# A change to a kernel

A Trainium2 kernel in Tile. Each change is traced through the code before it is run; then its result is given, and at the end why.

## The inputs

From the reference program:

~~~python
D_MODEL = 1024
BATCH = 1
SEQ = 256
DEPTH = 2
CHUNK = 64
N_META = 16
CONV_WIDTH = 31
POOL_WINDOWS = (2, 4, 8, 16)
N_POOL_GROUPS = len(POOL_WINDOWS)
POOL_GROUP = D_MODEL // N_POOL_GROUPS
D_FF = 2816
N_EXPERTS = 8
TOP_K = 2
D_FF_EXPERT = 3584
N_MIX_A = (DEPTH + 1) // 2
N_MIX_B = DEPTH // 2
N_DENSE = (DEPTH + 1) // 2
N_MOE = DEPTH // 2
RMS_EPS = 1e-6
LN_EPS = 1e-5
kernel_name = "hybrid_conv_pool_moe_encoder"
_drawn_inputs = setup_inputs
def setup_inputs(seed: int = 0) -> dict:
    key = jax.random.key(seed)
    ks = iter(jax.random.split(key, 32))
    D = D_MODEL
    def nrm(shape, fan_in):
        return jax.random.normal(next(ks), shape, jnp.float32) * (fan_in ** -0.5)
    def gain(shape):
        return 1.0 + 0.05 * jax.random.normal(next(ks), shape, jnp.float32)
    def bias(shape):
        return 0.02 * jax.random.normal(next(ks), shape, jnp.float32)
    return {
        "x": jax.random.normal(next(ks), (BATCH, SEQ, D), jnp.float32),
        "meta_tokens": jax.random.normal(next(ks), (N_META, D), jnp.float32),
        "conv_w_pw1": nrm((N_MIX_A, D, 2 * D), D),
        "conv_b_pw1": bias((N_MIX_A, 2 * D)),
        "conv_w_dw": nrm((N_MIX_A, CONV_WIDTH, D), CONV_WIDTH),
        "conv_b_dw": bias((N_MIX_A, D)),
        "conv_ln_g": gain((N_MIX_A, D)),
        "conv_ln_b": bias((N_MIX_A, D)),
        "conv_w_pw2": nrm((N_MIX_A, D, D), D),
        "conv_b_pw2": bias((N_MIX_A, D)),
        "pool_w_group": nrm((N_MIX_B, N_POOL_GROUPS, POOL_GROUP, POOL_GROUP), POOL_GROUP),
        "pool_scale": gain((N_MIX_B, D)),
        "ffn_w_gate": nrm((N_DENSE, D, D_FF), D),
        "ffn_w_up": nrm((N_DENSE, D, D_FF), D),
        "ffn_w_down": nrm((N_DENSE, D_FF, D), D_FF),
        "moe_w_router": nrm((N_MOE, D, N_EXPERTS), D),
        "moe_w_gate": nrm((N_MOE, N_EXPERTS, D, D_FF_EXPERT), D),
        "moe_w_up": nrm((N_MOE, N_EXPERTS, D, D_FF_EXPERT), D),
        "moe_w_down": nrm((N_MOE, N_EXPERTS, D_FF_EXPERT, D), D_FF_EXPERT),
        "mix_norm_g": gain((DEPTH, D)),
        "ffn_norm_g": gain((DEPTH, D)),
        "final_norm_g": gain((D,)),
    }
def setup_inputs(seed=0):
    import zlib
    import numpy as np
    out = dict(_drawn_inputs(seed))
    spreads = {}
    factors = {'conv_ln_b': 3.159}
    for name, (base, spread) in spreads.items():
        noise = np.random.default_rng([zlib.crc32(name.encode()), seed]).standard_normal(out[name].shape)
        drawn = base * np.exp(spread * noise) if base else spread * noise
        out[name] = __import__('jax').numpy.asarray(drawn.astype(out[name].dtype))
    for name, factor in factors.items():
        out[name] = (out[name] * factor).astype(out[name].dtype)
    return out
~~~

## The kernel

This version passes the check below. Parts that the changes do not touch are left out, as marked.

~~~python
import numpy as np
import concourse.bass as bass
import concourse.tile as tile
from concourse import mybir
F32 = mybir.dt.float32
F32R = mybir.dt.float32r
BF16 = mybir.dt.bfloat16
I32 = mybir.dt.int32
U32 = mybir.dt.uint32
AF = mybir.ActivationFunctionType
OP = mybir.AluOpType
PSUM = bass.MemoryType.PSUM
D = 1024
SEQ = 256
META = 16
T = SEQ + META
KC = D // 128
# ... lines 18 to 21 left out
NE = 8
# ... lines 23 to 26 left out
LN_EPS = 1e-5
RAW, RAW_BUFS, MORE_RAW = 2048, 10, (3, 2)
UNIT, W_BUFS = 1024, 4
FIRST_AHEAD, NORM_AFTER, INTERLEAVED = 3, 3, 4
WARM = [18, 18, 16, 14, 20, 48, 106]
PE_TAPS = ((4, 14), (5, TAPS), (6, TAPS), (7, TAPS))
# ... lines 33 to 39 stand in the diff
POOL_AFTER = (2, 4, 6, 7)
COLS = {}
_o = 0
for _n, _w in (("b_pw1", 16), ("w_dw", KC * TAPS), ("b_dw", KC), ("ln_g", KC), ("ln_b", KC),
               ("b_pw2", KC), ("mix_g0", KC), ("mix_g1", KC), ("ffn_g0", KC), ("ffn_g1", KC),
               ("pool_scale", KC), ("w_router", KC * NE)):
    COLS[_n] = slice(_o, _o + _w)
    _o += _w
NSMALL = _o
class Weights:
    def __init__(self, nc, raw_pool, hi_pool, lo_pool, tiles):
        self.nc, self.raw_pool, self.hi_pool, self.lo_pool = nc, raw_pool, hi_pool, lo_pool
        self.tiles, self.units = tiles, []
        for i, (_, sizes, *plain) in enumerate(tiles):
            s = 0
            for j, n in enumerate(sizes):
                self.units.append((i, s, n, j in (plain[0] if plain else ())))
# ... lines 57 to 63 stand in the diff
            self.held = pool
            return
        src, sizes, *_ = self.tiles[self.loaded]
        src = src() if callable(src) else src
        pool = pool or self.raw_pool
        t = pool.tile([128, RAW], F32, name="raw")
        s = 0
        if self.loaded == len(self.tiles) - 1:
            parts = [(n, None) for n in sizes]
        for n, behind in parts or [(sum(sizes), None)]:
            self.nc.sync.dma_start(t[:, s:s + n], src[:, s:s + n])
            if behind:
                behind()
            s += n
        self.raw[self.loaded], self.home[self.loaded] = t, pool
        self.loaded += 1
    def hi(self, upto=None):
        end = len(self.units) if upto is None else min(upto, len(self.units))
        while self.n_hi < end:
            i, s, n, plain = self.units[self.n_hi]
            if not plain and self.room >= self.ahead:
                break
            self.room += not plain
            if plain:
                self.done[self.n_hi] = (self.raw[i][:, s:s + n],)
            else:
                hi = self.hi_pool.tile([128, UNIT], F32R, name="w_hi")
                lo = self.lo_pool.tile([128, UNIT], F32R, name="w_lo")
                self.nc.scalar.copy(hi[:, :n], self.raw[i][:, s:s + n])
                self.done[self.n_hi] = (hi[:, :n], lo[:, :n])
            self.n_hi += 1
    def first(self, n_units, width):
        for j in range(n_units):
# ... lines 97 to 100 left out
            for c in range(0, n, width):
                yield self.raw[i][:, s + c:s + c + width], hi[:, c:c + width], lo[:, c:c + width]
        self.n_hi = self.n_lo = self.room = n_units
        del self.raw[0]
        self.load(self.home[0])
    def lo(self):
        while self.n_lo < self.n_hi:
            i, s, n, plain = self.units[self.n_lo]
            if not plain:
                hi, lo = self.done[self.n_lo]
                self.nc.vector.tensor_sub(lo, self.raw[i][:, s:s + n], hi.bitcast(F32))
            self.n_lo += 1
            if not plain:
                self.read(i)
    def read(self, i):
# ... lines 116 to 122 stand in the diff
            self.load(p)
    def scratch(self):
        return self.held.tile([128, RAW], F32, name="raw")
    def next(self):
        self.used += 1
        assert self.used <= self.n_lo
        return self.done.pop(self.used - 1)
    def release(self, n=1):
        for _ in range(n):
            i, *_, plain = self.units[self.freed]
            self.freed += 1
            if plain:
                self.read(i)
            else:
                self.room -= 1
        self.hi()
def body(tc, xT, w_pw1, w_pw2, w_gu, w_dn, w_pool, m_gate, m_up, m_down, small, moe_g,
# ... lines 140 to 143 left out
    PE, ACT, DVE, POOL = nc.tensor, nc.scalar, nc.vector, nc.gpsimd
    ctx = ExitStack()
    def pool(stack, name, bufs=1, **kw):
        return stack.enter_context(tc.tile_pool(name=name, bufs=bufs, reuse_waits="tile", **kw))
    ctx.enter_context(tc.manual_schedule())
    consts = pool(ctx, "consts")
    raw_pool = pool(ctx, "raw", RAW_BUFS)
    hi_pool = pool(ctx, "whi", W_BUFS)
    lo_pool = pool(ctx, "wlo", W_BUFS)
# ... lines 153 to 166 left out
    tiles = []
# ... lines 168 to 183 left out
    expert_at = {}
# ... lines 185 to 197 left out
    W = Weights(nc, raw_pool, hi_pool, lo_pool, tiles)
    load_x(0)
    W.load(parts=[(256, lambda k=k: load_x(k)) for k in (2, 4, 6)] +
           [(256, None), (512, None), (512, None)])
    W.load(parts=[(1024, None)] * 2)
# ... lines 203 to 205 left out
    POOL.iota(diff, pattern=[[1, SEQ]], base=0, channel_multiplier=-1,
              allow_small_or_imprecise_dtypes=True)
    diff_m = dconsts.tile([META, META], F32)
    POOL.iota(diff_m, pattern=[[1, META]], base=META, channel_multiplier=-1,
              allow_small_or_imprecise_dtypes=True)
    slots = consts.tile([128, 128], F32)
    POOL.iota(slots, pattern=[[1, 128]], base=1, channel_multiplier=0,
              allow_small_or_imprecise_dtypes=True)
# ... lines 214 to 226 left out
    ident = iw[0][:, :128]
# ... lines 228 to 233 left out
    twice = consts.tile([128, SMALL_CAP], F32)
# ... lines 235 to 237 left out
    g1 = consts.tile([128, KC], F32)
    def table(func):
        ACT.activation(spare, eps[:, 0:1], func)
    def rsqrt(dst, ms, e, scratch, n, p=128, beside=None):
        ev = RMS_EPS if e == 0 else LN_EPS
        s = scratch.tile([p, n], F32, name="rs_s", bufs=1)
        ACT.activation(s, ms, AF.Sqrt, bias=eps[:p, e:e + 1])
        if beside:
            beside()
        r0 = scratch.tile([p, n], F32, name="rs_r", bufs=1)
        DVE.reciprocal(r0, s)
        t1 = scratch.tile([p, n], F32, name="rs_t", bufs=1)
        DVE.scalar_tensor_tensor(t1, r0, -0.5, r0, op0=OP.mult, op1=OP.mult)
        DVE.scalar_tensor_tensor(t1, ms, ev, t1, op0=OP.add, op1=OP.mult)
        DVE.scalar_tensor_tensor(dst, t1, 1.5, r0, op0=OP.add, op1=OP.mult)
# ... lines 253 to 256 left out
        PE.matmul(ps, lhsT=w[0], rhs=x[0], start=first, stop=False)
        PE.matmul(ps, lhsT=w[0], rhs=x[1], start=False, stop=False)
        PE.matmul(ps, lhsT=w[1], rhs=x[0], start=False, stop=last)
# ... lines 260 to 274 left out
        ps = psum.tile([128, T], F32, name="mm")
# ... lines 276 to 283 left out
    def square(src, **kw):
        sq = tmp.tile([128, T], F32, name="sq", bufs=3)
# ... lines 286 to 293 left out
        PE.matmul(ps, lhsT=mean, rhs=x, start=(n == 0), stop=(n == KC - 1))
    with ExitStack() as cs:
# ... lines 296 to 305 left out
        for (raw, hi, lo), k in zip(W.first(2, 256), range(0, 2 * KC, 2)):
# ... lines 307 to 363 left out
        waiting, n_glu = [], [0]
        def evacuate(ps):
            waiting.append(ps)
# ... lines 367 to 387 left out
        W.ahead = FIRST_AHEAD
# ... lines 389 to 414 left out
        while diags:
# ... lines 416 to 436 left out
            if ABOUT in done and not cm:
                cm.append(pstat.tile([128, T], F32, name="cm"))
# ... lines 439 to 480 left out
        ws = [blocks(W.next(), KC) for _ in range(4)]
# ... lines 482 to 518 left out
    with ExitStack() as cs:
# ... lines 520 to 549 left out
        def pool_products(g, between=None):
            wh, wl = blocks(W.next(), 2)
            ps = [ppool.tile([128, 256], F32, name="pt") for _ in range(2)]
            ps.append(ppool.tile([META, 256], F32, name="pm", bufs=1))
# ... lines 554 to 563 left out
        for s in range(2):
# ... lines 565 to 571 left out
            for m in range(KC):
# ... lines 573 to 585 left out
                if s == 1:
                    g = col("mix_g1", m)
                    if last:
                        sq = square(h[:, m])
# ... lines 590 to 605 left out
        scratch = psum.tile([128, T], F32, name="mm")[:, :128]
# ... lines 607 to 610 left out
        yh, yl = (t.rearrange("p k t -> p (k t)")[:, :2 * D].rearrange("p (b d) -> p b d", b=2)
                  for t in (xh, xl))
        def weigh(g, src):
            d = slice(g * 256, g * 256 + 256)
            for b in range(2):
                r, hi, lo = rst[:, b:b + 1], yh[:, b, d], yl[:, b, d]
                ACT.activation(hi, src[b], AF.Copy, scale=r)
                DVE.scalar_tensor_tensor(lo, src[b], r, hi.bitcast(F32), op0=OP.mult,
                                         op1=OP.subtract)
# ... lines 620 to 629 left out
    xth = res.tile([128, 2, D], F32R, name="xth", bufs=1)
    xtl = res.tile([128, 2, D], F32R, name="xtl", bufs=1)
    rc = res.tile([128, 2, NE], F32, name="rc")
    posm = res.tile([128, 2, NE], F32, name="posm")
    posq = res.tile([128, 2, NE], F32, name="posq")
    rcq = res.tile([128, 2, NE, 3], F32, name="rcq")
    facts = res.tile([128, NE, 3], F32, name="facts")
    at = res.tile([128, NE], I32, name="at")
# ... lines 638 to 641 left out
    ids_i = res.tile([128, NE - 1], I32, name="ids_i")
    cnt_i = res.tile([128, 1], I32, name="cnt_i")
    rt = pool(ctx, "rt")
    with ExitStack() as cs:
# ... lines 646 to 689 left out
        def token_squares(i):
            src = feature_part(i)[0]
            to = src if i < 2 else feature_part(1)[0]
# ... lines 693 to 733 left out
        for t in range(2):
            ps = pp[:, t * NE:t * NE + NE]
            PE.matmul(ps, lhsT=upto, rhs=sel[:, t], start=True, stop=(t == 0))
            if t:
                PE.matmul(ps, lhsT=ones, rhs=sel[:, 0], start=False, stop=True)
        DVE.tensor_mul(posm, pp[:, :2 * NE].rearrange("p (t e) -> p t e", t=2), sel)
        token_squares(1)
        pc = tr[0][:, 0, 512 - NE:]
        for t in range(2):
            PE.matmul(pc, lhsT=ones, rhs=sel[:, t], start=(t == 0), stop=(t == 1))
# ... lines 744 to 749 left out
    def factors_of_tokens(beside):
# ... lines 751 to 753 left out
        DVE.tensor_scalar(mst, mst, 1.0 / D, None, op0=OP.mult)
        rsqrt(rst, mst, 0, rt, 2, beside=beside)
# ... lines 756 to 758 left out
        DVE.tensor_mul(dl, dl, rst)
        ACT.activation(ex, dl, AF.Exp)
    n_rest = NE - 1
    X = mybir.AxisListType.X
    def squares_of(scratch, i, n):
        t = scratch[:, 64 + 64 * i:64 + 64 * i + n * n_rest ** 2]
# ... lines 765 to 771 stand in the diff
        DVE.tensor_tensor(cmp, key[:, None, 1:].to_broadcast(shape),
                          key[:, 1:, None].to_broadcast(shape), op=OP.is_ge)
        DVE.reduce_sum(place, cmp, axis=X)
        DVE.memset(place_of[:, 0:1], 0.0)
        DVE.tensor_copy(place_of[:, 1:], place)
        DVE.tensor_tensor(hot, place[:, None, :].to_broadcast(shape),
                          slots[:, :n_rest, None].to_broadcast(shape), op=OP.is_equal)
# ... lines 779 to 784 stand in the diff
                          op0=OP.add)
        DVE.reduce_max(most, counts, axis=X)
        DVE.tensor_copy(cnt_i, most)
    def by_place(dst, src, scratch):
        shape = [128, 2, n_rest, n_rest]
        hot, t = squares_of(scratch, 0, 1), squares_of(scratch, 1, 2)
        DVE.tensor_tensor(t, src[:, :, None, 1:].to_broadcast(shape), hot.to_broadcast(shape),
                          op=OP.mult)
        DVE.reduce_sum(dst[:, :, 1:], t, axis=X)
        DVE.tensor_copy(dst[:, :, 0:1], src[:, :, 0:1])
    def of_tokens():
        for t in range(2):
            DVE.tensor_copy(rcq[:, t, :, 0], rst[:, t:t + 1].to_broadcast([128, NE]))
            DVE.tensor_copy(rcq[:, t, :, 1], token[:, t:t + 1].to_broadcast([128, NE]))
    wt = rt.tile([128, 2, 2], F32, name="wt")
    def weights_of_tokens(scratch):
        den = rt.tile([128, 2], F32, name="den")
        DVE.tensor_scalar(den, ex, 1.0, None, op0=OP.add)
        DVE.reciprocal(wt[:, :, 0], den)
        DVE.tensor_mul(wt[:, :, 1], wt[:, :, 0], ex)
        for t in range(2):
            DVE.tensor_scalar(rc[:, t], oh[:, t, 0], wt[:, t, 0:1], None, op0=OP.mult)
            DVE.scalar_tensor_tensor(rc[:, t], oh[:, t, 1], wt[:, t, 1:2], rc[:, t],
                                     op0=OP.mult, op1=OP.add)
        by_place(rcq[:, :, :, 2], rc, scratch)
    def rows_of_tokens(scratch):
        small, room = (scratch[:, i * NE:(i + 1) * NE] for i in range(2))
        has, row = (scratch[:, 32 + 16 * i:48 + 16 * i].rearrange("p (t e) -> p t e", t=2)
                    for i in range(2))
        t4, t4b = (scratch[:, 64 + 32 * i:96 + 32 * i].rearrange("p (t k e) -> p t k e", t=2, k=2)
                   for i in range(2))
        r4, m4 = (scratch[:, 128 + 4 * i:132 + 4 * i].rearrange("p (t k) -> p t k", t=2)
                  for i in range(2))
        s2, s4 = [128, 2, NE], [128, 2, 2, NE]
        DVE.tensor_scalar(small, place_of, float(BIG), None, op0=OP.is_ge)
        DVE.tensor_scalar(room, small, float(SMALL_CAP - CAP), float(CAP), op0=OP.mult, op1=OP.add)
        DVE.tensor_tensor(has, posm, room[:, None].to_broadcast(s2), op=OP.is_le)
        DVE.tensor_tensor(room, room, place_of, op=OP.mult)
        DVE.scalar_tensor_tensor(room, small, float(BIG * (CAP - SMALL_CAP) - CAP), room,
                                 op0=OP.mult, op1=OP.add)
        DVE.scalar_tensor_tensor(row, posm, -1.0, room[:, None].to_broadcast(s2),
                                 op0=OP.add, op1=OP.add)
        DVE.tensor_scalar(small, place_of, float(BIG - 1), None, op0=OP.not_equal)
        DVE.tensor_tensor(has, has, small[:, None].to_broadcast(s2), op=OP.mult)
        DVE.tensor_tensor(t4, oh, has[:, :, None].to_broadcast(s4), op=OP.mult)
        DVE.reduce_sum(m4, t4, axis=X)
        DVE.tensor_tensor(t4b, t4, row[:, :, None].to_broadcast(s4), op=OP.mult)
        DVE.reduce_sum(r4, t4b, axis=X)
        DVE.tensor_copy(rows_at, r4)
        DVE.tensor_mul(share, wt, m4)
    dense.close()
# ... lines 836 to 843 stand in the diff
            if width < 128:
                to = to.rearrange("p (a s) -> p a s", s=width)
                slot = slot[:, None].to_broadcast([128, 128 // width, width])
            if base:
                DVE.tensor_scalar(to, slot, float(base), own, op0=OP.add, op1=OP.is_equal)
            else:
                DVE.tensor_scalar(to, slot, own, None, op0=OP.is_equal)
    def gathered(ps, P, kk, width):
        for i in range(2):
            n = 0
            for x in (xth, xtl):
                for t in range(2):
                    PE.matmul(ps[:, i * width:(i + 1) * width],
# ... lines 857 to 862 stand in the diff
            PE.transpose(ps[:, i * n:(i + 1) * n], rows[:n, (kk + i) * 128:(kk + i + 1) * 128],
                         ident[:n, :n])
        src = ps[:, :2 * n].rearrange("p (i n) -> p i n", i=2)
        ACT.copy(x[:, :, :n], src)
        if not plain:
            DVE.tensor_sub(x[:, :, n:], src, x[:, :, :n].bitcast(F32))
    class Expert:
        def __init__(self, q, ws, pm):
            self.q, self.ws, self.pm, self.small = q, ws, pm, q >= BIG
            self.of, self.width = ("s", SMALL_CAP) if self.small else ("b", CAP)
            self.r, self.c = facts[:, q, 0:1], facts[:, q, 2:3]
            self.x = {}
        def tile(self, shape, dtype, name, bufs=1):
            return self.ws.tile(shape, dtype, name=name + self.of, bufs=bufs)
        def chunk(self, kk):
            n = self.width
            plain = kk == PLAIN_AT and not self.small
            self.x[kk] = self.tile(*(([128, 2, n], F32) if plain else ([128, 2, 2 * n], F32R)),
                                   "x%d" % kk)
            return self.x[kk], plain
        def assign(self, pos):
            self.P = self.ws.tile([128, 2, 128], F32R, name="P", bufs=2)
            assign(self.P, self.q, 0, self.width, pos)
        def features(self, kk, bank):
            x, plain = self.chunk(kk)
            n = self.width
            gathered(bank, self.P, kk, n)
            for i in range(2):
                g, src = g1[:, kk + i:kk + i + 1], bank[:, i * n:(i + 1) * n]
                ACT.activation(x[:, i, :n], src, AF.Copy, scale=g)
            if not plain:
                for i in range(2):
# ... lines 895 to 913 stand in the diff
        def factored_sums(self):
            self.sums = self.tile([128, SMALL_CAP], F32, "sums")
            DVE.tensor_scalar(self.sums, twice, self.r, None, op0=OP.mult)
        def back(self):
            ps = self.pm.tile([128, 512], F32, name="m")
            for t in range(2):
                PE.transpose(ps[:, t * 128:(t + 1) * 128], self.P[:, t].bitcast(F32), ident)
            last_PT.append(self.tile([128, 256], F32R, "PT"))
            ACT.copy(last_PT[0], ps[:, :256])
    last_PT, own_rows, fetched_rows = [], [], []
    dram = pool(ctx, "rows", space=bass.MemoryType.DRAM)
    x_rows = dram.tile([SEQ, D], F32, name="x_rows")
    y_rows = dram.tile([(BIG - 1) * CAP + (NE - BIG) * SMALL_CAP, D], F32, name="y_rows")
    def keep_rows(py, q, small):
        to, n = own_rows[q % 2], SMALL_CAP if small else CAP
        start = (BIG - 1) * CAP + (q - BIG) * n if small else q * n
        def keep(s):
            dst = to[:n, s * 512:(s + 1) * 512]
# ... lines 932 to 934 left out
        return [lambda: keep(0), lambda: keep(1), lambda: None,
                lambda: nc.scalar.dma_start(y_rows[start:start + n], to[:n])]
    def scatter(py, c, PT, pm, ws):
        y = {}
        def weigh(s, names=("yh", "yl")):
            yh, yl = y[s] = [ws.tile([128, 512], F32R, name=n, bufs=1) for n in names]
            ACT.activation(yh, py[s], AF.Copy, scale=c)
            DVE.scalar_tensor_tensor(yl, py[s], c, yh.bitcast(F32), op0=OP.mult,
                                     op1=OP.subtract)
        def rows(ps, s, ts=(0, 1)):
# ... lines 945 to 949 left out
    with ExitStack() as cs:
        ws = pool(cs, "mw", 2)
        pm = pool(cs, "mpm", 2, space=PSUM)
# ... lines 953 to 955 left out
        side = []
# ... lines 957 to 965 left out
        def project(ps, x, small, mid=None, behind=()):
# ... lines 967 to 999 left out
        def flip_small(gu, e):
            n = SMALL_CAP
            ps = pm.tile([128, 512], F32, name="m")
            for a, t in enumerate(gu):
                for j in range(4):
                    c = (a * 4 + j) * n
                    PE.matmul(ps[:, c:c + n], lhsT=t[:, j * 128:(j + 1) * 128], rhs=e.sums,
                              start=True, stop=True)
            v = ws.tile([128, 4 * n], F32, name="v", tag="ut", bufs=1)
            ACT.activation(v, ps[:, :4 * n], AF.Silu)
            DVE.tensor_mul(v, ps[:, 4 * n:], v)
            t = ws.tile([128, 4, 2 * n], F32R, name="hs", tag="hh", bufs=1)
            split(t[:, :, :n], t[:, :, n:], v.rearrange("p (j c) -> p j c", j=4))
            return t
        def down(py, hT, small, f, mid=None):
            for i in range(8):
                s, j = divmod(i, 4)
                if j % 2 == 0:
                    wh, wl = blocks(W.next(), 2)
                a, *b = [hT[:, j]] if small else flipped(hT, j)
                ps = py[s]
                first, last = f == 0 and j == 0, f == FT - 1 and j == 3
                PE.matmul(ps, lhsT=a, rhs=wh[:, j % 2], start=first, stop=False)
                if b:
                    PE.matmul(ps, lhsT=b[0], rhs=wh[:, j % 2], start=False, stop=False)
                PE.matmul(ps, lhsT=a, rhs=wl[:, j % 2], start=False, stop=last)
                if j % 2:
# ... lines 1027 to 1043 stand in the diff
            def products(ps, xs, src, first, last):
                t = w[:, n_w[0] % 2]
                n_w[0] += 1
                nc.sync.dma_start(t, src)
                for i, a in enumerate(xs):
                    PE.matmul(ps, lhsT=a, rhs=t, start=first and i == 0,
                              stop=last and i == len(xs) - 1)
# ... lines 1051 to 1072 stand in the diff
                        DVE.scalar_tensor_tensor(ht, pu, cr[:, 0:1], ht, op0=OP.mult, op1=OP.mult)
                        flip(ht, hT)
                        for s in range(2):
                            for j in range(4):
                                products(py[s], [t.bitcast(F32) for t in flipped(hT, j)],
                                         tile_of(m_down, q, f, s)[:, j * 512:(j + 1) * 512],
                                         f == 0 and j == 0, f == FT - 1 and j == 3)
                    ps = pm.tile([128, 512], F32, name="m")
                    for t in range(2):
                        PE.transpose(ps[:, t * 128:(t + 1) * 128], P[:, t].bitcast(F32), ident)
# ... lines 1083 to 1094 stand in the diff
        def all_features():
            token_lo(2)
            banks = [p.tile([128, 512], F32, name=n) for p, n in (
                (pm, "m"), (pm, "m"), (pg_pool, "pg"), (pu_pool, "pu"))]
            for kk, bank in zip((0, 6, 2, 4), banks):
                experts[0].features(kk, bank)
# ... lines 1101 to 1133 stand in the diff
            if last:
                W.ahead = LAST_AHEAD
# ... lines 1136 to 1150 stand in the diff
                        tile = res.tile([128, 2, D], F32, name="rows", tag=tag, bufs=1)
# ... lines 1152 to 1161 stand in the diff
                    kept[t, k] = (fetched_rows, own_rows)[k][t]
                    POOL.indirect_dma_start(
                        out=kept[t, k], out_offset=None, in_=y_rows[:, :],
                        in_offset=bass.IndirectOffsetOnAxis(ap=rows_at[:, t, k:k + 1], axis=0))
                def add_kept(t, k):
                    DVE.scalar_tensor_tensor(yacc[:, t], kept[t, k], share[:, t, k:k + 1],
                                             yacc[:, t], op0=OP.mult, op1=OP.add)
                assert not side
                for t in range(2):
                    for k in range(2):
# ... lines 1172 to 1181 stand in the diff
                new = experts[after_of[n_step]]
                behind = [lambda kk=kk, new=new: new.fetched(kk) for kk in range(0, KC, 2)]
            pg = pg_pool.tile([128, 512], F32, name="pg")
            hT = []
            def turn():
                if prev:
                    t, p = prev[0], prev[1]
                    hT.append(flip_small(t, p) if p.small else flip(t, flip_tiles()))
            project(pg, e.x, e.small, turn)
            W.release()
            if e.small:
                ht = [ws.tile([128, 512], F32, name=n, bufs=1) for n in ("ht", "ut")]
                ACT.copy(ht[0], pg)
                if f == 0:
                    e.factored_sums()
            else:
                ht = ws.tile([128, 512], F32, name="ht", bufs=1)
                ACT.activation(ht, pg, AF.Silu, scale=e.r)
            W.lo()
            pu = pu_pool.tile([128, 512], F32, name="pu")
            behind = project(pu, e.x, e.small, None, behind)
            W.release()
            if e.small:
                ACT.copy(ht[1], pu)
            else:
                DVE.scalar_tensor_tensor(ht, pu, e.r, ht, op0=OP.mult, op1=OP.mult)
            W.lo()
            for piece in behind:
                piece()
            if prev:
                _, p, pf = prev
                if pf == 0:
                    py_of[p.of] = sums(p.of)
                py = py_of[p.of]
                if last:
                    last_T = [[t[:, i] for i in range(2)] for t in [
                        ws.tile([128, 2, 256], F32R, name="last_T", tag="x%db" % k, bufs=1)
                        for k in (0, 2)]]
                down(py, hT[0], p.small, pf, (lambda: flip(ht, last_T)) if last else None)
                if pf == FT - 1:
                    side[:0] = keep_rows(py, p.q, p.small)
            prev = ht, e, f
        assert not side
# ... lines 1225 to 1231 stand in the diff
            sums_of[s] = [p.tile([128, 512], F32, name=n)
                          for p, n in (((pg_pool, "pg"), (pu_pool, "pu")),
                                       ((py_pool, "pys0"), (py_pool, "pys1")))[s]]
            rows(sums_of[s], s)
# ... lines 1236 to 1247 stand in the diff
                    table(AF.Sqrt)
                wh, wl = blocks(W.next(), 2)
                x = [flipped(last_T, j + i) for i in range(2)]
                for i in range(2):
                    for p in range(2):
                        PE.matmul(py[s], lhsT=x[i][p], rhs=wh[:, i], start=False, stop=False)
                if s and j:
                    put(0)
                for i in range(2):
                    PE.matmul(py[s], lhsT=x[i][0], rhs=wl[:, i], start=False,
                              stop=j == 2 and i == 1)
                beside()
            if s:
                add(0, 0)
                add(0, 1)
# ... lines 1263 to 1285 stand in the diff
    chunks = lambda a: c(a.reshape(-1, 128).T)
    x = np.concatenate([i["meta_tokens"], i["x"][0]], axis=0)
    a = {}
    a["xT"] = c(x.reshape(T, KC, 128).transpose(2, 1, 0))
    w = i["conv_w_pw1"][0].reshape(KC, 128, 2, KC, 128)
# ... lines 1291 to 1293 left out
    w = np.stack([i["ffn_w_gate"][0], i["ffn_w_up"][0]], axis=1).reshape(KC, 128, 2, FC, 128)
# ... lines 1295 to 1312 left out
    a["small"] = c(np.concatenate([parts[n] for n in COLS], axis=1))
    a["moe_g"] = c(i["ffn_norm_g"][1])
# ... lines 1315 to 1328 left out
~~~

## The check

Each version is built for the chip and then run in the instruction-level simulator with its race detector on. The run must end, and the outputs must be finite and agree with the reference within bounds. A version can fail by a data race, a semaphore race, a deadlock, NaN or inf, wrong values, a read of memory that it has not written, or a refusal by the build. The simulator fills memory that was never written with NaN and refuses most reads of bytes that still belong to an earlier tile. Tile gives a tile its slot at its first write; tiles of one tag take their slots in the order in which the code first writes them, while other ready work may be reordered; a deadlock over slots is found when the kernel is built. The race detector takes semaphore waits and drains, with what follows from them, as order. Queue order serves between TensorE's matmuls and transposes, except in the row-tile case below; on another engine it does not order a compute instruction's write after an earlier compute instruction's read, whatever the distance. It also counts as data races, when nothing orders them, two engines on one PSUM bank and 32-partition quadrant, reads included; two matmuls from different row tiles of one tiling mode into one bank and quadrant; and two Pool instructions in which different Q7 cores both read or both write the same 16 partitions, the cores being counted from each operand's start partition. A wait on an engine's compute instruction covers its earlier compute instructions. Most reads of SBUF or PSUM bytes last written under another tensor's name are refused, padding included.

## Change 1, to the kernel above

~~~diff
--- before.py
+++ after.py
@@ -33,7 +33,7 @@
 DG, SOONER, SUMS_LAG = 8, 12, 2
 ABOUT = 5
 LINE = 16
-ALONE, SUMS_FROM, QUIET = 6, 3, 3
+ALONE, IDS_AT, COUNT_AT, SUMS_FROM, QUIET = 6, 1, 2, 4, 3
 PLAIN_AT = 6
 BIG, CAP, SMALL_CAP = 5, 128, 64
 LAST_AHEAD, LAST_FLIP, LAST_TABLE = 3, 3, (0, 2)
@@ -57,7 +57,7 @@
                 s += n
         self.left = [len(sizes) for _, sizes, *_ in tiles]
         self.raw, self.home, self.done, self.ahead = {}, {}, {}, W_BUFS
-        self.held, self.room = None, 0
+        self.held, self.once, self.room = None, None, 0
         self.loaded = self.n_hi = self.n_lo = self.used = self.freed = 0
     def load(self, pool=None, parts=None):
         if self.loaded == len(self.tiles):
@@ -116,7 +116,8 @@
         self.left[i] -= 1
         if not self.left[i]:
             del self.raw[i]
-            self.load(self.home[i])
+            if self.home[i] is not self.once:
+                self.load(self.home[i])
     def more(self, pool, stack, i):
         p = pool(stack, "more_raw%d" % i, MORE_RAW[i])
         for _ in range(MORE_RAW[i]):
@@ -765,7 +766,7 @@
         return t.rearrange("p (t q e) -> p t q e", t=n, q=n_rest)
     def places(scratch):
         hot, cmp = (squares_of(scratch, i, 1)[:, 0] for i in range(2))
-        key, place, most = scratch[:, :NE], scratch[:, NE:NE + n_rest], scratch[:, 2 * NE:2 * NE + 1]
+        key, place = scratch[:, :NE], scratch[:, NE:NE + n_rest]
         shape = [128, n_rest, n_rest]
         DVE.scalar_tensor_tensor(key, counts, float(NE), slots[:, :NE], op0=OP.mult,
                                  op1=OP.subtract)
@@ -779,6 +780,10 @@
         DVE.tensor_tensor(cmp, hot, slots[:, None, :n_rest].to_broadcast(shape), op=OP.mult)
         DVE.reduce_sum(place, cmp, axis=X)
         DVE.tensor_copy(ids_i, place)
+    def count_most(scratch):
+        hot, cmp = (squares_of(scratch, i, 1)[:, 0] for i in range(2))
+        most = scratch[:, 0:1]
+        shape = [128, n_rest, n_rest]
         DVE.tensor_tensor(cmp, hot, counts[:, None, 1:].to_broadcast(shape), op=OP.mult)
         DVE.reduce_sum(counts[:, 1:], cmp, axis=X)
         DVE.tensor_scalar(counts[:, BIG:], counts[:, BIG:], float(CAP - SMALL_CAP), None,
@@ -836,8 +841,8 @@
     hs.close()
     cds.close()
     W.more(pool, ctx, 1)
-    yacc = pool(ctx, "yacc").tile([128, 2, D], F32, name="yacc")
-    POOL.memset(yacc, 0.0)
+    W.once = pool(ctx, "once")
+    W.load(W.once)
     def assign(P, q, base, width, pos):
         for t in range(2):
             to, slot, own = P[:, t], slots[:, :width], pos[:, t, q:q + 1]
@@ -857,6 +862,10 @@
                               lhsT=x[:, t, (kk + i) * 128:(kk + i + 1) * 128],
                               rhs=P[:, t, :width], start=(n == 0), stop=(n == 3))
                     n += 1
+    def fetch_rows(rows, q, n):
+        POOL.indirect_dma_start(
+            out=rows[:n], out_offset=None, in_=x_rows[:, :],
+            in_offset=bass.IndirectOffsetOnAxis(ap=at[:n, q:q + 1], axis=0))
     def gathered_rows(x, rows, kk, n, pm, plain):
         ps = pm.tile([128, 512], F32, name="m")
         for i in range(2):
@@ -895,19 +904,17 @@
                     g, src = g1[:, kk + i:kk + i + 1], bank[:, i * n:(i + 1) * n]
                     DVE.scalar_tensor_tensor(x[:, i, n:], src, g, x[:, i, :n].bitcast(F32),
                                              op0=OP.mult, op1=OP.subtract)
-        def factors(self):
-            ps = self.pm.tile([128, 512], F32, name="m")
+        def factors(self, n=3):
+            self.f = self.pm.tile([128, 512], F32, name="m")
             for t in range(2):
-                PE.matmul(ps[:, :3], lhsT=self.P[:, t].bitcast(F32), rhs=rcq[:, t, self.q],
-                          start=(t == 0), stop=(t == 1))
-            DVE.tensor_copy(facts[:, self.q], ps[:, :3])
-            DVE.tensor_copy(at[:, self.q:self.q + 1], ps[:, 1:2])
+                PE.matmul(self.f[:, :n], lhsT=self.P[:, t].bitcast(F32),
+                          rhs=rcq[:, t, self.q, :n], start=(t == 0), stop=(t == 1))
+        def known(self, n=3):
+            DVE.tensor_copy(facts[:, self.q, :n], self.f[:, :n])
+            DVE.tensor_copy(at[:, self.q:self.q + 1], self.f[:, 1:2])
         def fetch(self, rows):
-            n = self.width
             self.rows = rows
-            POOL.indirect_dma_start(
-                out=rows[:n], out_offset=None, in_=x_rows[:, :],
-                in_offset=bass.IndirectOffsetOnAxis(ap=at[:n, self.q:self.q + 1], axis=0))
+            fetch_rows(rows, self.q, self.width)
         def fetched(self, kk):
             x, plain = self.chunk(kk)
             gathered_rows(x, self.rows, kk, self.width, self.pm, plain)
@@ -1027,17 +1034,15 @@
                     if i == LAST_FLIP and mid:
                         mid()
                     beside()
-        def second_groups():
-            count = nc.values_load(cnt_i[0:1, 0:1], min_val=0, max_val=SEQ + CAP - SMALL_CAP,
-                                   skip_runtime_bounds_check_because="a count of the SEQ tokens")
+        def second_groups(count):
             hT = flip_tiles()
-            x = {kk: ws.tile([128, 2, 128], F32, name="x", tag="x%ds" % kk, bufs=1)
-                 for kk in range(0, KC, 2)}
-            w = ws.tile([128, 2, 512], F32, name="w", tag="yh", bufs=1)
-            ht = ws.tile([128, 512], F32, name="ut", bufs=1)
+            tile = raw_pool.tile([128, RAW], F32, name="raw")
+            x = tile[:, :1024].rearrange("p (k s) -> p k s", k=KC)
+            w = tile[:, 1024:].rearrange("p (n c) -> p n c", n=2)
+            ht = ws.tile([128, 512], F32, name="ht", bufs=1)
             cr = ws.tile([128, LINE], F32, name="cr2", bufs=1)[:, :3]
-            PT = hT[0][0][:, :256]
             P = ws.tile([128, 2, 128], F32R, name="P", bufs=2)
+            PT = ws.tile([128, 256], F32R, name="PT", tag="PTb", bufs=1)
             pg, pu = [p.tile([128, 512], F32, name=n) for p, n in ((pg_pool, "pg"), (pu_pool, "pu"))]
             py = sums("s")
             n_w = [0]
@@ -1051,22 +1056,20 @@
             with tc.If(count > CAP, preferred_fallthrough_block=False):
                 for q in range(NE):
                     assign(P, q, CAP if q < BIG else SMALL_CAP, 128, posq)
-                    for kk in range(0, KC, 2):
-                        ps = pm.tile([128, 512], F32, name="m")
-                        gathered(ps, P, kk, 128)
-                        for i in range(2):
-                            ACT.activation(x[kk][:, i], ps[:, i * 128:(i + 1) * 128], AF.Copy,
-                                           scale=g1[:, kk + i:kk + i + 1])
                     ps = pm.tile([128, 512], F32, name="m")
                     for t in range(2):
                         PE.matmul(ps[:, :3], lhsT=P[:, t].bitcast(F32), rhs=rcq[:, t, q],
                                   start=(t == 0), stop=(t == 1))
                     DVE.tensor_copy(cr, ps[:, :3])
+                    DVE.tensor_copy(at[:, q:q + 1], ps[:, 1:2])
+                    fetch_rows(fetched_rows[0], q, 128)
+                    for kk in range(0, KC, 2):
+                        gathered_rows(x[:, kk:kk + 2], fetched_rows[0], kk, 128, pm, True)
                     for f in range(FT):
                         for src, ps in ((m_gate, pg), (m_up, pu)):
                             for k in range(KC):
                                 p, i = divmod(k, KC // 2)
-                                products(ps, [x[k - k % 2][:, k % 2]],
+                                products(ps, [x[:, k]],
                                          tile_of(src, q, f, p)[:, i * 512:(i + 1) * 512],
                                          k == 0, k == KC - 1)
                         ACT.activation(ht, pg, AF.Silu, scale=cr[:, 0:1])
@@ -1083,12 +1086,13 @@
                     ACT.copy(PT, ps[:, :256])
                     weigh, rows = scatter(py, cr[:, 2:3], PT, pm, ws)
                     for s in range(2):
-                        weigh(s, ("ht", "yl"))
+                        weigh(s)
                         for t in range(2):
                             ps = pm.tile([128, 512], F32, name="m")
                             rows([ps], s, [t])
                             y = yacc[:, t, s * 512:(s + 1) * 512]
                             DVE.tensor_add(y, ps, y)
+                norm_and_store()
         experts = {0: Expert(0, ws, pm)}
         experts[0].assign(posm)
         after_assign()
@@ -1101,33 +1105,33 @@
         factors_of_tokens(all_features)
         exponentials()
         scratch = ws.tile([128, 256], F32, name="scratch", tag="PTb", bufs=1)
-        places(scratch)
-        by_place(posq, posm, scratch)
-        for q in range(1, NE):
-            expert_at[q] = nc.values_load(
-                ids_i[0:1, q - 1:q], engines=(mybir.EngineType.SP,), min_val=1, max_val=NE - 1,
-                skip_runtime_bounds_check_because="each is one of experts 1 to 7")
         of_tokens()
-        weights_of_tokens(scratch)
-        second_groups()
         gain1 = [ws.tile([128, 256], F32, name="gain1", tag="x%ds" % kk, bufs=1)
                  for kk in range(0, KC, 2)]
         for i, t in enumerate(gain1):
-            nc.scalar.dma_start(t, bass.AP(tensor=moe_g.tensor, offset=moe_g.offset + i * 256,
+            nc.gpsimd.dma_start(t, bass.AP(tensor=moe_g.tensor, offset=moe_g.offset + i * 256,
                                            ap=[[0, 128], [1, 256]]))
         table(AF.Silu)
-        side += [experts[0].factors, lambda: rows_of_tokens(scratch),
-                 lambda: DVE.tensor_add(twice, ident[:, :64], ident[:, 64:128])]
+        side += [lambda: experts[0].factors(2),
+                 lambda: (experts[0].known(2), places(scratch)),
+                 lambda: (count_most(scratch), by_place(posq, posm, scratch)),
+                 lambda: (weights_of_tokens(scratch),
+                          DVE.tensor_add(twice, ident[:, :64], ident[:, 64:128]))]
+        before = lambda: None
         for q in range(1, NE):
             e = experts[q] = Expert(q, ws, pm)
-            side += [lambda e=e: e.assign(posq), e.factors]
+            side += [lambda e=e, before=before: (before(), e.assign(posq)), e.factors]
+            before = e.known
             if q == BIG - 1:
-                side.append(e.back)
+                before = lambda e=e: (e.known(), e.back())
+        side.append(before)
         after_of = {ALONE - 1: BIG}
         for n_step, (q, f) in enumerate(steps):
             if f == FT - 1 and q + 1 not in (BIG, NE):
                 after_of[n_step] = q + 1
         prev, py_of, n_fetched = None, {}, 0
+        def fetch(q):
+            experts[q].fetch(fetched_rows[n_fetched % 2])
         for n_step, (q, f) in enumerate(steps):
             e = experts[q]
             last = n_step == len(steps) - 1
@@ -1136,15 +1140,24 @@
                 gain = W.scratch()
                 nc.scalar.dma_start(gain[:, :D], bass.AP(
                     tensor=final_g.tensor, offset=final_g.offset, ap=[[0, 128], [1, D]]))
+            if n_step == IDS_AT:
+                for i in range(1, NE):
+                    expert_at[i] = nc.values_load(
+                        ids_i[0:1, i - 1:i], engines=(mybir.EngineType.SP,), min_val=1,
+                        max_val=NE - 1,
+                        skip_runtime_bounds_check_because="each is one of experts 1 to 7")
+            if n_step == COUNT_AT:
+                count = nc.values_load(cnt_i[0:1, 0:1], min_val=0,
+                                       max_val=SEQ + CAP - SMALL_CAP,
+                                       skip_runtime_bounds_check_because="a count of SEQ tokens")
             if n_step == SUMS_FROM:
+                yacc = W.once.tile([128, 2, D], F32, name="raw")
                 x_of = {}
-                def sums_begin(t):
+                def gains(t):
                     x_of[t] = ws.tile([128, D], F32, name="x_of", tag="yh", bufs=1)
-                    DVE.tensor_add(x_of[t], xth[:, t].bitcast(F32), xtl[:, t].bitcast(F32))
-                def gains(t):
                     for i, g in enumerate(gain1):
-                        x = x_of[t][:, i * 256:(i + 1) * 256]
-                        DVE.tensor_mul(x, x, g)
+                        c = slice(i * 256, (i + 1) * 256)
+                        DVE.tensor_mul(x_of[t][:, c], yacc[:, t, c], g)
                     nc.gpsimd.dma_start(x_rows[t * 128:(t + 1) * 128], x_of[t])
                 def freed():
                     for rows, tag in ((own_rows, "xth"), (fetched_rows, "xtl")):
@@ -1152,10 +1165,11 @@
                         rows += [tile[:, i] for i in range(2)]
                 pieces = []
                 for t in range(2):
-                    pieces += [lambda t=t: sums_begin(t),
-                               lambda t=t: DVE.tensor_add(yacc[:, t], x_of[t], yacc[:, t]),
+                    pieces += [lambda t=t: DVE.tensor_add(yacc[:, t], xth[:, t].bitcast(F32),
+                                                          xtl[:, t].bitcast(F32)),
                                lambda t=t: gains(t)]
-                side[:0] = pieces + [freed]
+                temp = ws.tile([128, 256], F32, name="scratch", tag="ut", bufs=1)
+                side[:0] = pieces + [freed, lambda: rows_of_tokens(temp)]
             if n_step == len(steps) - 1:
                 kept = {}
                 def bring(t, k):
@@ -1172,10 +1186,11 @@
                         bring(t, k)
                 side += [lambda: None] * 5
                 side += [lambda t=t, k=k: add_kept(t, k) for t in range(2) for k in range(2)]
-            if n_step + 1 in after_of:
-                new = after_of[n_step + 1]
-                assert n_step > SUMS_FROM
-                experts[new].fetch(fetched_rows[n_fetched % 2])
+            if n_step + 1 in after_of and n_step > SUMS_FROM:
+                fetch(after_of[n_step + 1])
+                n_fetched += 1
+            if n_step in after_of and n_step - 1 <= SUMS_FROM:
+                fetch(after_of[n_step])
                 n_fetched += 1
             behind = []
             if n_step in after_of:
@@ -1225,7 +1240,6 @@
         weigh, rows = scatter(py, experts[BIG - 1].c, last_PT[0], pm, ws)
         sq = ws.tile([128, 2, 2], F32, name="sq", bufs=1)
         r = ws.tile([128, 2], F32, name="r", bufs=1)
-        junk = ws.tile([128, 512], F32, name="junk", tag="ht", bufs=1)
         cols = [slice(s * 512, s * 512 + 512) for s in range(2)]
         sums_of = {}
         def put(s):
@@ -1236,12 +1250,13 @@
         def add(s, t):
             y = yacc[:, t, cols[s]]
             DVE.tensor_add(y, sums_of[s][t], y)
-        def squares(s, t):
+        def squares(junk, s, t):
             ACT.activation(junk, yacc[:, t, cols[s]], AF.Square, scale=D ** -0.5,
                            accum_out=sq[:, s, t:t + 1])
-        o = [ws.tile([128, 512], F32, name="o", tag=k, bufs=1) for k in ("x4b", "ut")]
+        o = [[ws.tile([128, 512], F32, name="o", tag=k, bufs=1), own_rows[t][:, :512]]
+             for t, k in enumerate(("x4b", "ut"))]
         def gained(t):
-            POOL.tensor_mul(o[t], yacc[:, t, cols[0]], gain[:, :512])
+            POOL.tensor_mul(o[t][0], yacc[:, t, cols[0]], gain[:, :512])
         for s in range(2):
             for j in range(0, 4, 2):
                 if (s, j) == LAST_TABLE:
@@ -1263,23 +1278,27 @@
             weigh(s, (("yh", "yl"), ("hh", "hl"))[s])
         warm(pm.tile([128, 512], F32, name="m")[:, :128], WARM[4])
         put(1)
-        for t in range(2):
-            gained(t)
-            squares(0, t)
-        for t in range(2):
-            add(1, t)
-            squares(1, t)
-        DVE.tensor_add(sq[:, 0], sq[:, 0], sq[:, 1])
-        rsqrt(r, sq[:, 0], 0, ws, 2)
-        for t in range(2):
-            for s in range(2):
-                y, f = yacc[:, t, cols[s]], r[:, t:t + 1]
-                if s == 0:
-                    y = o[t]
-                    ACT.activation(y, y, AF.Copy, scale=f)
-                else:
-                    DVE.scalar_tensor_tensor(y, y, f, gain[:, 512:D], op0=OP.mult, op1=OP.mult)
-                (nc.scalar, nc.sync)[s].dma_start(out[t * 128:(t + 1) * 128, cols[s]], y)
+        def norm_and_store(add=lambda s, t: None):
+            junk = ws.tile([128, 512], F32, name="junk", tag="ht", bufs=1)
+            for t in range(2):
+                gained(t)
+                squares(junk, 0, t)
+            for t in range(2):
+                add(1, t)
+                squares(junk, 1, t)
+            DVE.tensor_add(sq[:, 0], sq[:, 0], sq[:, 1])
+            rsqrt(r, sq[:, 0], 0, ws, 2)
+            for t in range(2):
+                for s in range(2):
+                    y, f = o[t][s], r[:, t:t + 1]
+                    if s == 0:
+                        ACT.activation(y, y, AF.Copy, scale=f)
+                    else:
+                        DVE.scalar_tensor_tensor(y, yacc[:, t, cols[1]], f, gain[:, 512:D],
+                                                 op0=OP.mult, op1=OP.mult)
+                    (nc.scalar, nc.sync)[s].dma_start(out[t * 128:(t + 1) * 128, cols[s]], y)
+        norm_and_store(add)
+        second_groups(count)
     ctx.close()
 def layout(i):
     c = np.ascontiguousarray
~~~

### Trace

1. The hunks, in order.
- Constants: `IDS_AT`=1, `COUNT_AT`=2, `SUMS_FROM` 3→4.
- `Weights`: new `once`; `read` skips the reload when the home pool is `once`.
- `places` loses `most`; new `count_most(scratch)` rewrites `counts`, writes `cnt_i`.
- Pool `yacc` and its memset go; pool `once` (bufs 1) takes one more weight load.
- `fetch_rows` is factored out; `factors` splits into `factors` (PE, PSUM tag `m`) and `known` (DVE read).
- `second_groups(count)`: `x`, `w` become views of one `raw` tile; `ht` on tag `ht`; `PT` on tag `PTb`; rows come through `fetch_rows`; `weigh(s)` uses `yh`, `yl`; `norm_and_store()` ends the `If`.
- Routing work moves into `side`; `gain1` loads move to the Pool queue.
- `values_load` calls move to steps 1 and 2; `yacc` is a `raw` tile of `once`; `rows_of_tokens` works in `temp` (tag `ut`); the fetch rule changes.
- The tail becomes `norm_and_store`; `o[t][1]` is `own_rows[t][:, :512]`; `second_groups` runs last.

2. `side` by hand. Items 0-3 are `factors(2)`, `known(2)+places`, `count_most+by_place`, `weights_of_tokens+twice`. Each q=1..7 adds two items, and one final `before` follows: 4+14+1 = 19. The old list held 3+14+1 = 18. `down` calls `beside()` under `if j % 2:`, four times per call. The body of `beside` and the calls inside `project` are left out, so the drain rate cannot be counted. With D_FF_EXPERT 3584 in 512-wide pieces, FT = 7.

3. Does expert 0 read its factor before it is written? `ACT.activation(ht, pg, AF.Silu, scale=e.r)` reads `facts[:, 0, 0:1]` after the first `project` of step 0. The writer is `known(2)`, now item 1; before it was item 0. Step 0 has no `prev`, so only `project` drains, and two pops in that first call are needed. `ids_i` (item 1) is read at step 1 and `cnt_i` (item 2) at step 2, both weaker demands. The deciding lines 967-999 are left out, so this stays open.

4. `known(2)` leaves `facts[:, 0, 2]` unwritten. Readers of `.c`: `scatter(py, experts[BIG - 1].c, ...)`, which is q=4 with n=3. Other experts go through `keep_rows`, whose printed signature takes no `c`; weights enter by `share`. `rcq[:, t, 0, :2]` is written by `of_tokens()` ahead of item 0. Column 2 for q≥1 comes from item 3, ahead of item 5. No printed read meets the gap.

5. `count_most` rewrites `counts`. `places` reads `counts` into `key` in item 1, before that. `hot` sits at scratch columns 64:113 and `cmp` at 128:177; `most` at column 0 overwrites `key`, which is dead by then. `by_place` reads `hot` and writes 128:226, inside 256 columns. `rows_of_tokens` overwrote 64:128 and now uses `temp`, so `hot` survives until item 3.

6. Tag `m`, bufs 2, with `self.f` held across an item. Sequence: `f` allocated in item k, read by `known` at the start of item k+1. Between them `flip` or `gathered_rows` may allocate `m`. One allocation takes the other slot; the slot of `f` is released only after the later `known` on DVE. Under `manual_schedule`, an allocation that needs the slot of `f` and whose DVE evacuation precedes `known` would deadlock. Between the pops of the first `project` of a step only `turn` allocates, and its place is left out. One flip per step fits in two slots. At `before` for q=4, `e.known()` precedes `e.back()`, freeing `f` first.

7. Tag `P`, bufs 2. `back` for q=4 runs in the item that then assigns P5; P6 takes P4's slot an item pair later, after the transposes. `back` allocates tag `PT`+`b` = `PTb`, shared with `scratch`, whose last use is now item 3, far ahead of item 12.

8. `temp` on tag `ut`, bufs 1. It is created at step 4 and first written by item 7 of the pushed pieces (three... the list is 2 per t, so 4 pieces, `freed`, then `rows_of_tokens` as item 5). The first small expert follows step `ALONE - 1` = 5, so the next `ut` write, `ACT.copy(ht[1], pu)`, comes after step 5. Steps 4 and 5 give eight pops in `down` alone, six needed. `temp` is written and finished first.

9. The fetch rule. `after_of[5] = BIG`. Step 4: `5 in after_of and 4 > 4` is false; step 5: `5 - 1 <= 4` holds, so `fetch(5)` runs at the top of step 5. It needs `fetched_rows` from `freed` (pop 5 of step 4), both `x_rows` stores (pops 2 and 4) and `at[:, 5]` from `known` of q=5, item 14 of the original list. `down` gives four pops, so one pop in `project` covers `freed`. Item 14 needs 15 pops over steps 0-3; `down` supplies 12, and three must come from eight `project` calls. `n_fetched` is read at call time in the same scope.

10. `yacc` in `once`. Its size is 2×1024×4 = 8192 B, equal to `RAW` fp32 and to the removed pool: no growth. The weight tile in `once` is loaded just after `W.more(pool, ctx, 1)`, among the first expert tiles; each step consumes six tiles of 2048 columns, and at most 16 are in flight, so it is read by step 2 or 3. `read` skips the reload, so no third tile competes. The first write `DVE.tensor_add(yacc[:, t], xth, xtl)` covers each half whole, replacing the memset.

11. `gain1` loads from the Pool queue are fp32 to fp32 broadcasts, legal on SWDGE. Tags `x%ds` are released after `gains` at step 4, before the small expert's chunks at step 5.

12. The tail. `o[t][1]` writes `own_rows[t]` on DVE after `add_kept` read it on DVE; both touch one tile, so the dependency is tracked. `yacc` is no longer scaled in place, so the second norm sees raw sums. Inside the `If`, `norm_and_store()` rewrites `out`; the `If` is scheduled as a discrete unit after the first stores.

13. Slots inside the `If`. `ht` (tag `ht`) is created outside, first written inside; the inner `junk` needs that slot after the last read of `ht`, at q=7's `flip`, which lies earlier in the block. A release placed after the block would deadlock; that is builder behaviour on which the Trainium skill does not say. The earlier code had `hT[0][0]` read through `PT` alongside `weigh(s, ("ht", "yl"))`, with no outer tile on those tags. `raw_pool.tile` needs a free slot: `gain` holds one of `W.held`'s pool, and the other slots are free once loading ends. `gathered_rows` with plain copies fp32 into fp32. Empty slots give `at` = 0, a written row.

14. Weighing. No printed line gives a certain fault. Open risks, by order met: the factor of step 3, the held `m` tile of step 6, the outer `ht` against the inner `junk` of step 13 (a build deadlock). The riskiest new access is `yacc` in the `once` slot, closed by `if self.home[i] is not self.once`. The forecast is a pass, with deadlock the next likeliest.

Verdict before the run: it passes the check (chance of passing: 57 in 100).

### Result

The version passed the check. It also gave the right result on a Trainium2 chip.

## Why change 1 passed

A near version deadlocked:

~~~text
DeadlockException: Deadlock detected!
Tile ht_12289 (needed by I-12356, InstActivation from kernel.py::1075) is waiting for a slot of tag 'ht' (without tag= or offset=, a tile's tag is its name) of pool 'mw' (bufs=1); all of that tag's slots are held by junk_12186.
If the tiles on a line above must be live at the same time, raise bufs= for their tag or give some of them another tag.
  line 1344, in kernel: with tile.TileContext(nc) as tc:
~~~

From that version to this one:

~~~diff
--- before.py
+++ after.py
@@ -1241,5 +1241,4 @@
         sq = ws.tile([128, 2, 2], F32, name="sq", bufs=1)
         r = ws.tile([128, 2], F32, name="r", bufs=1)
-        junk = ws.tile([128, 512], F32, name="junk", tag="ht", bufs=1)
         cols = [slice(s * 512, s * 512 + 512) for s in range(2)]
         sums_of = {}
@@ -1252,5 +1251,5 @@
             y = yacc[:, t, cols[s]]
             DVE.tensor_add(y, sums_of[s][t], y)
-        def squares(s, t):
+        def squares(junk, s, t):
             ACT.activation(junk, yacc[:, t, cols[s]], AF.Square, scale=D ** -0.5,
                            accum_out=sq[:, s, t:t + 1])
@@ -1281,10 +1280,11 @@
         put(1)
         def norm_and_store(add=lambda s, t: None):
+            junk = ws.tile([128, 512], F32, name="junk", tag="ht", bufs=1)
             for t in range(2):
                 gained(t)
-                squares(0, t)
+                squares(junk, 0, t)
             for t in range(2):
                 add(1, t)
-                squares(1, t)
+                squares(junk, 1, t)
             DVE.tensor_add(sq[:, 0], sq[:, 0], sq[:, 1])
             rsqrt(r, sq[:, 0], 0, ws, 2)
~~~

Tag `ht` of pool `mw` has one slot, and the tail now puts several tiles on it in turn. What keeps it right is `junk = ws.tile([128, 512], F32, name="junk", tag="ht", bufs=1)` standing inside `norm_and_store`, so each call gets its own tile. The first `junk` ends at `squares(junk, 1, t)` of `norm_and_store(add)`. The `ht` of `second_groups` then takes the slot at its first write, `ACT.activation(ht, pg, AF.Silu, scale=cr[:, 0:1])`. The second `junk` follows the last `flip(ht, hT)`.

The near version made one `junk` outside, written by both calls. It held the slot until the `norm_and_store()` that ends the `If`, and that call needs `yacc` sums that come through `ht`. The message names the pair: `ht_12289`, needed by I-12356, waits while `junk_12186` holds the tag's only slot.

The rule comes from the check and the message: a tile gets its slot at its first write, and two tiles live together cannot share a `bufs=1` tag.

The outer `junk` line also stood in the kernel before the change. There `second_groups()` ran before the experts, its `ht` was named `ut`, and `junk` was the tag's last tile. No message shows whether `count > CAP` held in the simulator or chip run.

The trace in hindsight. The forecast was right. Step 13 came nearest: it paired `ht` with the inner `junk` but left that open and never tested the first call's `junk` against `ht`, the pair that deadlocks the near version. Step 14 ranked `yacc` riskiest instead.

Step 9, "needs 15 pops over steps 0-3", is false: the fetch is at step 5, so item 14 may also be popped in step 4, behind the six items pushed there. That makes 15+6 = 21 pops over steps 0-4, of which `down` gives 16 if each `beside()` pops one.

Steps 2, 3, 6, 8, 9 and 10 rested on left-out lines (`beside`, `project`, `steps`, `tiles`). The pass settles the doubts of steps 3 and 6, and the build settles the slot doubt of step 13.

To carry over. When a block is moved or called twice and its tiles share a `bufs=1` tag, list every tile on that tag from first write to last use in code order. A scratch tile created once and used by both calls spans whatever is written on that tag between them.
